# A change to a kernel

A Trainium2 kernel in raw Bass. Each change is traced through the code before it is run; then its result is given, and at the end why.

## The inputs

From the reference program:

~~~python
D_MODEL = 1024
BATCH = 1
SEQ = 512
DEPTH = 1
RET_HEADS = 4
RET_DK = 64
RET_DV = 128
RET_CHUNK = 128
NSA_HEADS = 8
NSA_GROUPS = 2
NSA_HPG = NSA_HEADS // NSA_GROUPS
NSA_DH = 64
CMP_LEN = 32
CMP_STRIDE = 16
CMP_HIDDEN = 128
SLC_LEN = 64
SLC_TOPK = 16
WIN = 512
NSA_QB = 64
D_FF = ((8 * D_MODEL + 3 * 256 - 1) // (3 * 256)) * 256
ROPE_THETA = 10000.0
EPS = 1e-6
NEG = -1e30
FORCE = 1e6
IN_SIZES = (RET_HEADS * RET_DK, RET_HEADS * RET_DK, RET_HEADS * RET_DV, RET_HEADS * RET_DV,
            NSA_HEADS * NSA_DH,
            NSA_GROUPS * NSA_DH, NSA_GROUPS * NSA_DH,
            NSA_GROUPS * NSA_DH, NSA_GROUPS * NSA_DH,
            NSA_GROUPS * NSA_DH, NSA_GROUPS * NSA_DH,
            3 * NSA_HEADS)
IN_COLS = sum(IN_SIZES)
IN_SPLITS = tuple(int(v) for v in np.cumsum(IN_SIZES)[:-1])
MIX_WIDTH = RET_HEADS * RET_DV + NSA_HEADS * NSA_DH
kernel_name = 'hybrid_retention_nsa_block'
_drawn_inputs = setup_inputs
def setup_inputs(seed: int = 0) -> dict:
    key = jax.random.key(seed)
    k = jax.random.split(key, 20)
    def nrm(kk, shape, s):
        return jax.random.normal(kk, shape, jnp.float32) * s
    L, D, DH = DEPTH, D_MODEL, NSA_DH
    return {
        'x': nrm(k[0], (BATCH, SEQ, D), 1.0),
        'c': nrm(k[1], (BATCH, D), 1.0),
        'ln_mix_g': 1.0 + nrm(k[2], (L, D), 0.02),
        'ln_ffn_g': 1.0 + nrm(k[3], (L, D), 0.02),
        'w_ada': nrm(k[4], (L, D, 6 * D), 0.5 * D ** -0.5),
        'b_ada': nrm(k[5], (L, 6 * D), 0.01),
        'w_in': nrm(k[6], (L, D, IN_COLS), D ** -0.5),
        'cmp_pe_k': nrm(k[7], (L, CMP_LEN, DH), 0.02),
        'cmp_w1_k': nrm(k[8], (L, CMP_LEN * DH, CMP_HIDDEN), (CMP_LEN * DH) ** -0.5),
        'cmp_w2_k': nrm(k[9], (L, CMP_HIDDEN, DH), CMP_HIDDEN ** -0.5),
        'cmp_pe_v': nrm(k[10], (L, CMP_LEN, DH), 0.02),
        'cmp_w1_v': nrm(k[11], (L, CMP_LEN * DH, CMP_HIDDEN), (CMP_LEN * DH) ** -0.5),
        'cmp_w2_v': nrm(k[12], (L, CMP_HIDDEN, DH), CMP_HIDDEN ** -0.5),
        'w_out': nrm(k[13], (L, MIX_WIDTH, D), MIX_WIDTH ** -0.5),
        'w_ff_gate': nrm(k[14], (L, D, D_FF), D ** -0.5),
        'w_ff_up': nrm(k[15], (L, D, D_FF), D ** -0.5),
        'w_ff_down': nrm(k[16], (L, D_FF, D), D_FF ** -0.5),
        'ln_final_g': 1.0 + nrm(k[17], (D,), 0.02),
    }
def setup_inputs(seed=0):
    import zlib
    import numpy as np
    out = dict(_drawn_inputs(seed))
    spreads = {}
    factors = {'ln_mix_g': 8.0,
     'ln_ffn_g': 8.0,
     'b_ada': 5.059,
     'cmp_pe_k': 8.0,
     'cmp_w1_k': 4.308,
     'cmp_w2_k': 4.128,
     'cmp_pe_v': 51.091,
     'ln_final_g': 8.009}
    for name, (base, spread) in spreads.items():
        noise = np.random.default_rng([zlib.crc32(name.encode()), seed]).standard_normal(out[name].shape)
        drawn = base * np.exp(spread * noise) if base else spread * noise
        out[name] = jnp.asarray(drawn.astype(out[name].dtype))
    for name, factor in factors.items():
        out[name] = (out[name] * factor).astype(out[name].dtype)
    return out
~~~

## The kernel

This version passes the check below. Parts that the changes do not touch are left out, as marked.

~~~python
from contextlib import ExitStack
import numpy as np
import concourse.bass as bass
from concourse import mybir
F32 = mybir.dt.float32
F32R = mybir.dt.float32r
ALU = mybir.AluOpType
ACT = mybir.ActivationFunctionType
AX = mybir.AxisListType
P = 128
T, D, DFF = 512, 1024, 2816
TT, KT, FT = T // P, D // P, DFF // P
RH, RDK, RDV = 4, 64, 128
NH, NG, HPG, DH = 8, 2, 4, 64
CL, CS, CHID = 32, 16, 128
NC = T // CS - CL // CS + 1
CP = 32
EPS = 1e-6
BIG = 1e30
QSCALE = -(DH ** -0.5)
C_CMP = 2048
C_Q = 1536
C_WIN = 2560
# ... lines 24 to 31 stand in the diff
U0_OUT = U_IN
U0_GU = U0_OUT + U_OUT
U0_DOWN = U0_GU + U_GU
# ... lines 35 to 41 stand in the diff
EARLY = 8
ADA = [1, 0, 2, 4, 3, 5]
ADA_START = 16
# ... lines 45 to 51 stand in the diff
        items += [("early", 4 * q + j) for j in range(4)] + [("w", q)]
    a = ADA_START
# ... lines 54 to 61 stand in the diff
            items.append(("ada", a))
            a += 1
    return items
def block_kernel(nc, x, c, ln_mix_g, ln_ffn_g, w_ada, b_ada, w_in, cmp_pe_k, cmp_w1_k, cmp_w2_k,
# ... lines 66 to 77 left out
    def ada_ops(j):
        return 8 * (j // 2 + 1) - (j + 1) % 2 if j < ADA_START else ADA_OPS + j - ADA_START + 1
    with ExitStack() as ctx:
        KB = 1024
        BASE = 16512
        def at(name, shape, dt, kb):
            return nc.alloc_sbuf_tensor_at(name, shape, dt, offset=BASE + int(kb * KB))
        small_at = [112 * KB + 4128]
        def small(name, shape, dt=F32):
            kb = small_at[0] / KB
            small_at[0] += (4 * int(np.prod(shape[1:])) + 31) // 32 * 32
            return at(name, shape, dt, kb)
# ... lines 90 to 100 left out
        cst = at("cst", [P, K_N], F32, 112)
        R = 122
# ... lines 103 to 107 left out
        QTh = at("QTh", [P, HPG, T], F32R, R)
        QTl = at("QTl", [P, HPG, T], F32R, R + 8)
        KTh = at("KTh", [P, 2, T], F32R, R + 16)
        KTl = at("KTl", [P, 2, T], F32R, R + 20)
# ... lines 112 to 116 left out
        rg = at("rg", [P, TT, RH * RDV], F32, R + 44)
        stage = at("stage", [P, TT, 512], F32, R + 54)
        rot = at("rot", [P, TT, 512], F32, R + 62)
        rt = at("rt", [P, 2, 512], F32, R + 70)
        flat = at("flat", [P, CL * DH], F32, R + 74)
        Pr = at("Pr", [P, 3, T], F32, R + 54)
# ... lines 123 to 128 stand in the diff
        pcT = at("pcT", [P, NG, P], F32, 106)
        tmpo = at("tmpo", [P, T], F32, 107)
        sqj = at("sqj", [P, T], F32, 109)
        wxh = at("wxh", [P, OUT_TAIL, D], F32R, R + 16)
# ... lines 133 to 137 left out
        xb = at("xb", [P, 2, D], F32, R + 76)
        sg = at("sg", [P, 2, T], F32, R + 76)
        h2 = at("h2", [P, 2, 4, P], F32, 108)
        BD = small("BD", [P, NG, HPG * DH])
# ... lines 142 to 149 stand in the diff
        mods = small("mods", [P, 4, KT])
        ones = at("ones", [P, P], F32, R + 52)
        ssq = small("ssq", [P, TT])
        ssq2 = small("ssq2", [P, TT])
# ... lines 154 to 157 left out
        gates = small("gates", [P, TT, 3 * NH])
# ... lines 159 to 164 left out
        ident = cst[:, K_ID:K_ID + P]
        rope = cst[:, K_ROPE:K_ROPE + TT * P].rearrange("p (t n) -> p t n", t=TT)
        cmask = cst[:, K_CMASK:K_CMASK + TT * CP].rearrange("p (t n) -> p t n", t=TT)
        ps = ctx.enter_context(nc.psum_tensor("ps", [P, 8, 512], F32))
        kv_dram = nc.dram_tensor("kv_scratch", (T, 2 * P), F32, kind="Internal").ap()
        def sem(name):
            return ctx.enter_context(nc.semaphore(name))
        raw_in = [sem(f"raw_in{i}") for i in range(RAW)]
        early_in = [sem(f"early_in{i}") for i in range(EARLY)]
        rows_in, biases_in, ident_in, const_in, w1_in, w2_in = sem("rows_in"), sem("biases_in"), sem("ident_in"), sem("const_in"), sem("w1_in"), sem("w2_in")
        bias1_in, bias2_in = sem("bias1_in"), sem("bias2_in")
        gfin_in, decay_in, flat_in = sem("gfin_in"), sem("decay_in"), sem("flat_in")
        x_in = [sem(f"x_in{t}") for t in range(TT)]
        xagain_in, kv_out = sem("xagain_in"), sem("kv_out")
        out_done = [sem(f"out_done{t}") for t in range(TT)]
        w_hi, w_lo, unit_used, ada_used = sem("w_hi"), sem("w_lo"), sem("unit_used"), sem("ada_used")
        ones_set, rowsT, cols_ok, c_silu, mod_sum, mod_read = (sem(n) for n in ("ones_set", "rowsT", "cols_ok", "c_silu", "mod_sum", "mod_read"))
        w_scaled = sem("w_scaled")
        h2b_ok, sqv_done = sem("h2b_ok"), sem("sqv_done")
        h_full = sem("h_full")
        sq_done, xn_done, xT_ps, xT_ok, h_hi, h_lo = (sem(n) for n in ("sq_done", "xn_done", "xT_ps", "xT_ok", "h_hi", "h_lo"))
# ... lines 186 to 191 stand in the diff
        cs_ps, c_pre, c_exp, c_den, c_T, cT_ok, c_o = (sem(n) for n in ("cs_ps", "c_pre", "c_exp", "c_den", "c_T", "cT_ok", "c_o"))
        y_sum, r_s, r_dec, r_y, r_sq, r_norm = (sem(n) for n in ("y_sum", "r_s", "r_dec", "r_y", "r_sq", "r_norm"))
        mixT_ps, mix_hi, mix_lo = (sem(n) for n in ("mixT_ps", "mix_hi", "mix_lo"))
# ... lines 195 to 200 stand in the diff
        def unit(u):
            if u < U0_OUT:
                c0, n = CHUNKS[u // UPC]
                k = 2 * (u % UPC)
# ... lines 205 to 209 left out
            if u < U0_DOWN:
                f, up = divmod(u - U0_GU, 2)
                w = w_ff_up if up else w_ff_gate
                return (w[:, f * P:(f + 1) * P].rearrange("(k p) n -> p k n", p=P),
                        lambda s: s.rearrange("p (k n) -> p k n", k=KT))
# ... lines 215 to 223 stand in the diff
                return wxh[:, k, 0:n], wxl[:, k, 0:n]
            return wh[:, u % SPLIT, 0:n], wl[:, u % SPLIT, 0:n]
        def size(u):
            return 2 * CHUNKS[u // UPC][1] if u < U0_OUT else D
        @block.sync
        def _(sp):
            def refill(n):
                if n >= RAW:
                    kind, j = ring[n - RAW]
                    if kind == "w":
                        sp.wait_ge(w_lo, j + 1)
                    else:
                        sp.wait_ge(ada_used, ada_ops(j))
                kind, j = ring[n]
                slot = n % RAW
                if kind == "w":
                    src, view = unit(j)
                    sp.dma_start(view(raw[:, slot, :]), src).then_inc(raw_in[slot], 16)
# ... lines 242 to 280 left out
        def _(pool):
# ... lines 282 to 305 left out
            for u in range(UNITS):
# ... lines 307 to 314 left out
                if u == 18:
                    pool.wait_ge(mlp1, 1)
                    pool.dma_start(ga2[:, :], b_ada[5 * D:6 * D].partition_broadcast(P)).then_inc(bias2_in, 16)
# ... lines 318 to 321 left out
        def _(a):
# ... lines 323 to 326 left out
                a.wait_ge(act_step, steps[0])
            def wait_used(u):
# ... lines 329 to 337 stand in the diff
                else:
                    a.wait_ge(a_used, u - U0_DOWN + 1)
            def high(u):
                slot, count = place[("w", u)]
                n = size(u)
                a.wait_ge(raw_in[slot], count)
                if U0_GU <= u < U0_GU + SPLIT:
                    wait_used(u - SPLIT - OUT_TAIL)
                elif u >= U0_GU or SPLIT <= u < U0_OUT + SPLIT:
                    wait_used(u - SPLIT)
                if U0_OUT <= u < U0_GU or u >= U0_DOWN:
                    a.wait_ge(w_scaled, u - U0_OUT + 1 if u < U0_GU else U_OUT + u - U0_DOWN + 1)
                a.activation(split(u, n)[0], raw[:, slot, 0:n], ACT.Copy).then_inc(w_hi, 1)
            a.dma_start(cst[:, 0:P], consts[:, 0:P]).then_inc(ident_in, 16)
            a.wait_ge(ones_set, 1)
            for dst, src in ((0, c), (8, ln_mix_g), (16, ln_ffn_g)):
                v = src.rearrange("(r n) -> r n", n=P)
                a.dma_start(rows[dst:dst + v.shape[0], :], v).then_inc(rows_in, 16)
# ... lines 356 to 366 left out
            a.activation(identR[:, :], ident, ACT.Copy).then_inc(consts_r, 1)
            a.wait_ge(const_in, 16)
            a.activation(maskR[:, :], cst[:, K_MASK:K_MASK + P], ACT.Copy).then_inc(consts_r, 1)
            high(0)
            for k in range(KT):
                a.wait_ge(xT_ps, k + 1)
                a.activation(xT[:, k, :], ps[:, k % 4, :], ACT.Copy).then_inc(xT_ok, 1)
            for k in range(KT):
                if k % 2 and k < KT - 1:
                    high(k // 2 + 1)
                a.wait_ge(mod_read, k // 2 + 1)
# ... lines 378 to 380 left out
                a.activation(hf[:, k % 2, :], xT[:, k, :], ACT.Identity, bias=mods[:, 1, k:k + 1],
                             scale=mods[:, 0, k:k + 1]).then_inc(h_full, 1)
                a.wait_ge(h_full, k + 1)
# ... lines 384 to 410 stand in the diff
                    if ch == K_CMP:
                        a.wait_ge(proj_ev, t + 1)
                        a.dma_start(kv_dram[t * P:(t + 1) * P, :], stage[:, t, 0:2 * P]).then_inc(kv_out, 16)
            def load_blocks():
                a.wait_ge(kv_out, 16 * TT)
                a.wait_ge(flat_zero, 1)
                for kv in range(2):
                    for g in range(NG):
                        row = (kv * NG + g) * CP
                        col = (kv * NG + g) * DH
                        src = kv_dram[0:NC * CS, col:col + DH].rearrange("(c l) d -> c l d", l=CS)
                        nxt = kv_dram[CS:(NC + 1) * CS, col:col + DH].rearrange("(c l) d -> c l d", l=CS)
                        dst = flat[row:row + NC, :].rearrange("c (h l d) -> c h l d", h=2, d=DH)
                        a.dma_start(dst[:, 0], src).then_inc(flat_in, 16)
                        a.dma_start(dst[:, 1], nxt).then_inc(flat_in, 16)
# ... lines 426 to 439 stand in the diff
                ins.then_inc(rot_hi, 1)
            for v in range(U_PROJ):
                if v and v % UPC == 0:
                    evacuate(v // UPC - 1)
                if v:
# ... lines 445 to 460 stand in the diff
                b, hd = divmod(n % 16, 8)
                head = hd % NG * HPG + hd // NG
# ... lines 463 to 465 left out
                a.activation(Pr[:, n % 3, 0:w], ps[:, s_bank(n), 0:w], ACT.Exp, bias=mn[:, n % 8:n % 8 + 1], scale=-1.0,
                             accum_out=den[:, i % 2, b, head:head + 1]).then_inc(p_exp, 1)
            def pT_copy(n):
# ... lines 469 to 472 left out
                a.activation(PT[:, n % 2, 0:w], ps[:, 2, 0:w], ACT.Copy).then_inc(pT_ok, 1)
            def mix_high(i):
                a.wait_ge(mixT_ps, i + 1)
                a.activation(hTh[:, :, i * P:(i + 1) * P], ps[:, 6:8, :].rearrange("p b (k q) -> p (b k) q", k=4),
                             ACT.Copy).then_inc(mix_hi, 1)
            def ret_squares(i):
                a.wait_ge(r_y, RH * (i + 1))
                for h in range(RH):
                    ins = a.activation(sqj[:, h * P:(h + 1) * P], ps[:, 7, h * P:(h + 1) * P], ACT.Square,
                                       accum_out=yss[:, h:h + 1])
# ... lines 483 to 494 stand in the diff
                    ret_squares(i - 1)
                if i >= 1 and s == mix_step(i) + 1:
                    mix_high(i - 1)
                if s == 9 and i < TT:
                    a.wait_ge(c_pre, i + 1)
                    a.activation(pc[:, :, :], sc[:, :, :], ACT.Exp, scale=-1.0).then_inc(c_exp, 1)
                if s == 10 and i < TT:
                    a.wait_ge(c_T, i + 1)
                    a.activation(pcT[:, :, :], ps[:, 6, 0:2 * P].rearrange("p (g q) -> p g q", g=NG), ACT.Copy).then_inc(cT_ok, 1)
            a.wait_ge(pv, 16 * TT)
            a.wait_ge(r_norm, TT)
# ... lines 506 to 553 left out
        def _(v_):
# ... lines 555 to 560 left out
            def ada_early(q, ops):
                for o in ops:
# ... lines 563 to 565 left out
                    dst = acc[:, i, 2 * q * P:2 * (q + 1) * P]
                    src = early[:, j % EARLY, 2 * kk * P:2 * (kk + 1) * P]
# ... lines 568 to 572 left out
            def ada(j):
                g, k = divmod(j, KT)
                slot, count = place[("ada", j)]
                if k == 0 and g in (3, 4):
                    d.wait_ge(mod_sum, {3: 4, 4: 6}[g])
                if k == 0 and g == 5:
                    d.wait_ge(mlp1, 1)
                d.wait_ge(raw_in[slot], count)
                dst = acc2[:, :] if g == 5 else acc[:, g % 2, :]
                if k == 0:
                    d.tensor_scalar(dst, raw[:, slot, :], cs[:, k:k + 1], None, ALU.mult).then_inc(ada_used, 1)
                else:
                    d.wait_ge(ada_used, ada_ops(j) - 1)
                    d.scalar_tensor_tensor(dst, raw[:, slot, :], cs[:, k:k + 1], dst, ALU.mult, ALU.add).then_inc(ada_used, 1)
            def mod_columns(n, i, c0, k0, k1, b_off, g_off):
                d.wait_ge(mod_sum, n)
                dst = mods[:, i, k0:k1]
                add = d.tensor_tensor(dst, ps[:, 7, c0:c0 + k1 - k0], cols[:, b_off + k0:b_off + k1], ALU.add)
                if g_off is None:
                    return add
                then(add)
                return d.tensor_tensor(dst, dst, cols[:, g_off + k0:g_off + k1], ALU.mult)
# ... lines 595 to 649 left out
            def rope_chunk(ch, tiles):
                for t in tiles:
                    if TT * ch + t:
                        d.wait_ge(roped, TT * ch + t)
                    d.wait_ge(proj_ev, TT * ch + t + 1)
                    if ch == K_CMP:
                        src = stage[:, t, 2 * P:3 * P].rearrange("p (h x) -> p h x", x=DH)
                        dst = rot[:, t, 0:P].rearrange("p (h x) -> p h x", x=DH)
                        rotate(src, rope[:, t, :], 2, dst).then_inc(roped, 1)
                    elif ch == K_Q:
                        if t == 0:
                            d.wait_ge(rotT, 1)
                        src = stage[:, t, :].rearrange("p (h x) -> p h x", x=DH)
# ... lines 663 to 676 stand in the diff
            def rot_low(n):
# ... lines 678 to 685 stand in the diff
                                                 QTh[:, :, t * P:(t + 1) * P].bitcast(F32), ALU.mult, ALU.subtract)
                ins.then_inc(rot_lo, 1)
            def flat_add(b):
                d.wait_ge(flatT_ps, b + 1)
                for kv in range(2):
                    src = ps[:, 6, :].rearrange("p (j n) -> p j n", j=4)[:, :, kv * 2 * CP:(kv + 1) * 2 * CP]
                    pe_ = cols[:, 56 + 16 * kv + 4 * b:60 + 16 * kv + 4 * b].unsqueeze(2).broadcast_to([P, 4, 2 * CP])
# ... lines 693 to 702 stand in the diff
                d.wait_ge(kc_rot, 1)
                d.wait_ge(ones_set, 3)
                for g in range(NG):
                    for h in range(HPG):
                        ins = d.tensor_copy(BD[CP * h:CP * (h + 1), g, h * DH:(h + 1) * DH],
                                            ps[0:CP, 6, P + g * DH:P + (g + 1) * DH])
# ... lines 709 to 715 stand in the diff
                if v == 8:
                    mod_rows(5, ga1, 0)
                if v == 10:
# ... lines 719 to 734 stand in the diff
                if n >= 8:
                    d.wait_ge(p_exp, n - 7)
# ... lines 737 to 739 left out
            def add_branch(i, b):
# ... lines 741 to 745 left out
                y = mix[:, i % 2, 512:1024]
                d.tensor_tensor(y, y, tmpo[:, :], ALU.add).then_inc(y_sum, 1)
                d.wait_ge(y_sum, 3 * i + b + 1)
# ... lines 749 to 760 stand in the diff
                then(d.tensor_tensor(mnc[:, :], mnc[:, :], gates[:, i, 0:NH], ALU.mult))
                if i == 0:
                    then(d.tensor_scalar(mnc[:, :], mnc[:, :], cst[:, K_VALID:K_VALID + 1], None, ALU.mult))
            def cmp_out(i):
# ... lines 765 to 767 left out
                d.tensor_tensor(heads_view(mix[:, i % 2, 512:1024]), heads_view(ps[:, 7, :]),
                                mnc[:, :].unsqueeze(2).broadcast_to([P, NH, DH]), ALU.mult).then_inc(y_sum, 1)
                d.wait_ge(y_sum, 3 * i + 1)
            def ret_decay(i, h):
# ... lines 772 to 777 left out
                d.tensor_tensor(ats[:, h % 2, 0:w], ps[:, 6, 0:w], decay[:, h, (TT - 1 - i) * P:TT * P], ALU.mult).then_inc(r_dec, 1)
            def ret_var(i):
                d.wait_ge(r_sq, i + 1)
                d.tensor_scalar(yss[:, :], yss[:, :], 1.0 / RDV, EPS, ALU.mult, ALU.add).then_inc(var_ok, 1)
            def ret_norm(i):
# ... lines 783 to 791 stand in the diff
                d.tensor_tensor(hTl[:, :, i * P:(i + 1) * P], ps[:, 6:8, :].rearrange("p b (k q) -> p (b k) q", k=4),
                                hTh[:, :, i * P:(i + 1) * P].bitcast(F32), ALU.subtract).then_inc(mix_lo, 1)
            for n in range(16 * TT + 7):
# ... lines 795 to 810 stand in the diff
                if i >= 1 and s == mix_step(i) + 1:
                    mix_low(i - 1)
# ... lines 813 to 822 left out
            def residual(t):
                d.wait_ge(d_ps, t + 1)
                d.wait_ge(xagain_in, 16 * TT)
                d.tensor_tensor(x1[:, t, :], ps[:, 2 * t:2 * t + 2, :].rearrange("p b n -> p (b n)"), x1[:, t, :], ALU.add).then_inc(x1_ok, 1)
                d.wait_ge(sq2, t + 1)
                d.tensor_scalar(rstd[:, t:t + 1], ssq[:, t:t + 1], 1.0 / D, EPS, ALU.mult, ALU.add).then_inc(var_ok, 1)
# ... lines 829 to 883 left out
        def _(pe):
            mm = pe.matmul
            def product(o, ah_, al_, bh_, bl_, first, last):
                mm(o, ah_, bh_, start=first, stop=False)
                mm(o, ah_, bl_, start=False, stop=False)
                return mm(o, al_, bh_, start=False, stop=last)
# ... lines 890 to 901 left out
            def sum_columns(i, c0, ks):
                for n, k in enumerate(ks):
                    ins = mm(ps[:, 7, c0 + n:c0 + n + 1], acc[:, i, k * P:(k + 1) * P], ones[:, 0:1], start=True, stop=True)
                return ins
            def sum_rows(g, half, bank=7):
                pe.wait_ge(ada_used, ada_ops(KT * (g + 1) - 1))
                src = acc2 if g == 5 else acc[:, g % 2, :]
                mm(ps[:, bank, :], ones[:, :], src[:, half * 512:(half + 1) * 512], start=True, stop=True).then_inc(mod_sum, 1)
            def modulation(q):
                pe.wait_ge(ada_used, 16 * (q + 1))
                if q:
                    pe.wait_ge(mod_read, q)
                sum_columns(0, 4 * q, (2 * q, 2 * q + 1))
                sum_columns(1, 4 * q + 2, (2 * q, 2 * q + 1)).then_inc(mod_sum, 1)
            pe.wait_ge(ones_set, 2)
            modulation(0)
            def flat_transposes(b):
# ... lines 919 to 922 left out
                for j in range(4):
                    ins = pe.transpose(ps[:, 6, j * P:(j + 1) * P], flat[:, (4 * b + j) * P:(4 * b + j + 1) * P], ident)
                ins.then_inc(flatT_ps, 1)
# ... lines 926 to 939 stand in the diff
            for v in range(U_PROJ):
                ch, q = divmod(v, UPC)
                n = CHUNKS[ch][1]
                pe.wait_ge(w_lo, v + 1)
                bh, bl = (w.rearrange("p (k n) -> p k n", k=2) for w in split(v, 2 * n))
                for t in range(TT):
                    if v < UPC - 1 and t == TT // 2:
                        modulation(q + 1)
                    if ch and q == 0:
                        pe.wait_ge(proj_ev, TT * (ch - 1) + t + 1)
                    for kk in range(2):
# ... lines 951 to 953 left out
                        tok = slice(t * P, (t + 1) * P)
                        ins = product(ps[:, t, 0:n], hTh[:, k, tok], hTl[:, k, tok], bh[:, kk, :], bl[:, kk, :], k == 0, k == KT - 1)
# ... lines 956 to 962 stand in the diff
                if v == 7:
                    pe.wait_ge(mod_read, 4)
                    sum_rows(2, 0)
                if v == 9:
                    pe.wait_ge(mod_read, 5)
                    sum_rows(2, 1)
                if v == 13:
                    pe.wait_ge(flatT_ok, 4)
                    pe.wait_ge(w1_in, 32)
                    pe.wait_ge(mod_read, 6)
# ... lines 973 to 977 left out
                if v == 14:
                    pe.wait_ge(mlp1_silu, 1)
                    pe.wait_ge(w2_in, 32)
                    for kv in range(2):
                        for g in range(NG):
# ... lines 983 to 1008 stand in the diff
                product(o, QTh[g0:g1, h, qs], QTl[g0:g1, h, qs], KTh[g0:g1, b, 0:w], KTl[g0:g1, b, 0:w], True, False)
                mm(ps[:, s_bank(n), i * P:w], identR[:, :], maskR[:, :], start=False, stop=True).then_inc(s_ps, 1)
            def transposes(n):
                i = n // 16
                pe.wait_ge(p_exp, n + 1)
# ... lines 1014 to 1030 left out
            def cmp_scores(i):
                if i == 0:
                    pe.wait_ge(kcT_lo, 1)
                    pe.wait_ge(mod_read, 8)
# ... lines 1035 to 1045 stand in the diff
                if h == 0:
                    pe.wait_ge(cT_ok, i + 1)
                if RH * i + h:
# ... lines 1049 to 1053 left out
            def ret_values(i, h):
                pe.wait_ge(r_dec, RH * i + h + 1)
                pe.wait_ge(proj_ev, TT * K_RV + (1 if i == 0 else TT))
                if h == 0:
                    pe.wait_ge(y_sum, 3 * i + 1)
                for j in range(i + 1):
                    ins = mm(ps[:, 7, h * P:(h + 1) * P], ats[:, h % 2, j * P:(j + 1) * P], rv[:, j, h * P:(h + 1) * P],
# ... lines 1061 to 1087 stand in the diff
                    scores(n)
                if 3 <= n <= 16 * TT + 2:
# ... lines 1090 to 1101 stand in the diff
                    mix_transposes(i - 1)
                if s == 8 and i < TT:
                    cmp_scores(i)
# ... lines 1105 to 1199 left out
def shape_constants():
# ... lines 1201 to 1212 left out
    end = np.arange(CP) * CS + CL - 1
    seen = (end[None, :] <= np.arange(T)[:, None]) & (np.arange(CP) < NC)[None, :]
# ... lines 1215 to 1220 stand in the diff
    diff = (TT - 1 - x[None, :] // P) * P + x[None, :] % P - q[:, None]
    dec = np.where(diff[None] >= 0, np.exp(log_g[:, None, None] * np.maximum(diff, 0)[None]), 0.0)
# ... lines 1223 to 1245 left out
~~~

## The check

Each version is built for the chip and then run in the instruction-level simulator with its race detector on. The run must end, and the outputs must be finite and agree with the reference within bounds. A version can fail by a data race, a semaphore race, a deadlock, NaN or inf, wrong values, a read of memory that it has not written, or a refusal by the build. The simulator fills memory that was never written with NaN and refuses most reads of bytes that still belong to an earlier tile. The race detector takes semaphore waits and drains, with what follows from them, as order. Queue order serves between TensorE's matmuls and transposes, except in the row-tile case below; on another engine it does not order a compute instruction's write after an earlier compute instruction's read, whatever the distance. It also counts as data races, when nothing orders them, two engines on one PSUM bank and 32-partition quadrant, reads included; two matmuls from different row tiles of one tiling mode into one bank and quadrant; and two Pool instructions in which different Q7 cores both read or both write the same 16 partitions, the cores being counted from each operand's start partition. A wait on an engine's compute instruction covers its earlier compute instructions. Most reads of SBUF or PSUM bytes last written under another tensor's name are refused, padding included.

## Change 1, to the kernel above

~~~diff
--- before.py
+++ after.py
@@ -24,8 +24,8 @@
 C_RQK = 0
 C_RV = 512
 C_RG = 1024
-CHUNKS = [(C_CMP, 512), (C_Q, 512), (C_WIN, 280), (C_RQK, 512), (C_RG, 512), (C_RV, 512)]
-K_CMP, K_Q, K_WIN, K_RQK, K_RG, K_RV = range(6)
+CHUNKS = [(C_CMP, 512), (C_Q, 512), (C_RQK, 512), (C_WIN, 280), (C_RV, 512), (C_RG, 512)]
+K_CMP, K_Q, K_RQK, K_WIN, K_RV, K_RG = range(6)
 UPC = 4
 U_PROJ = UPC * K_RV
 U_IN, U_OUT, U_GU, U_DOWN = UPC * len(CHUNKS), KT, 2 * FT, FT
@@ -35,7 +35,9 @@
 UNITS = U0_DOWN + U_DOWN
 OUT_TAIL = KT // 2
 DOWN_TAIL = 3
-RV_STEPS = 16
+LATE_STEPS = 2 * TT * UPC
+THREE = 36
+assert THREE % 6 == 0 and THREE > LATE_STEPS
 OUT_STEPS = (39, 41, 43, 51)
 SPLIT = 4
 RAW = 7
@@ -45,7 +47,8 @@
 ADA_LATE = 5 * KT
 ADA_OPS = 4 * ADA_START
 K_ID, K_MASK, K_ROPE, K_CMASK, K_VALID, K_CROPE = 0, 128, 256, 768, 896, 900
-K_N = 1028
+K_GROUP = 1028
+K_N = 1030
 def stream():
     items = []
     for q in range(UPC):
@@ -54,8 +57,8 @@
     for u in range(3, UNITS):
         if u > 3:
             items.append(("w", u))
-        if u <= U_PROJ:
-            upto = ADA_START - (-(ADA_LATE - ADA_START) * (u - 2) // (U_PROJ - 2))
+        if u <= U_PROJ + 2:
+            upto = ADA_START - (-(ADA_LATE - ADA_START) * (u - 2) // U_PROJ)
         else:
             upto = min(KT * len(ADA), a + 2)
         while a < upto:
@@ -123,6 +126,8 @@
         PT = at("PT", [P, 2, T], F32, R + 60)
         mix = at("mix", [P, 2, D], F32, R + 64)
         ats = at("ats", [P, 2, T], F32, R + 72)
+        stage_w = at("stage_w", [P, TT, P], F32, R + 74)
+        rot_w = at("rot_w", [P, TT, P], F32, R + 44)
         decay = at("decay", [P, RH, T], F32, R + 76)
         sc = at("sc", [P, NH, CP], F32, 104)
         pc = at("pc", [P, NH, CP], F32, 105)
@@ -142,8 +147,8 @@
         w2 = small("w2", [P, 2, DH])
         identR = small("identR", [P, P], F32R)
         maskR = small("maskR", [P, P], F32R)
-        KCh = small("KCh", [P, CP], F32R)
-        KCl = small("KCl", [P, CP], F32R)
+        KCh = small("KCh", [P, NG, CP], F32R)
+        KCl = small("KCl", [P, NG, CP], F32R)
         rows = at("rows", [P, P], F32, 108)
         cols = small("cols", [P, 88])
         cs = small("cs", [P, KT])
@@ -186,6 +191,7 @@
         proj_ev, roped, rotT, rot_hi, rot_lo = (sem(n) for n in ("proj_ev", "roped", "rotT", "rot_hi", "rot_lo"))
         flat_zero, flatT_ps, flatT_ok, mlp1, mlp1_silu, mlp2, kc_rot, bd_ok, kcT, kcT_hi, kcT_lo = (
             sem(n) for n in ("flat_zero", "flatT_ps", "flatT_ok", "mlp1", "mlp1_silu", "mlp2", "kc_rot", "bd_ok", "kcT", "kcT_hi", "kcT_lo"))
+        late_ps, rg_ok = sem("late_ps"), sem("rg_ok")
         consts_r, var_ok, rstd_ok = sem("consts_r"), sem("var_ok"), sem("rstd_ok")
         N_X, N_RET, N_X1, N_X2 = 1, 2, 2 + TT, 2 + 2 * TT
         s_ps, s_min, p_exp, p_T, pT_ok, pv = (sem(n) for n in ("s_ps", "s_min", "p_exp", "p_T", "pT_ok", "pv"))
@@ -195,6 +201,7 @@
         o_ps, x1_ok, sq2, xb_ok, xbT, h2_ok, h2_hi, h2_lo = (sem(n) for n in ("o_ps", "x1_ok", "sq2", "xb_ok", "xbT", "h2_ok", "h2_hi", "h2_lo"))
         gate_ps, up_ps, sg_ok, act_ok, a_hi, a_lo, a_used = (sem(n) for n in ("gate_ps", "up_ps", "sg_ok", "act_ok", "a_hi", "a_lo", "a_used"))
         d_ps, x2_ok, sq3, y_ok = (sem(n) for n in ("d_ps", "x2_ok", "sq3", "y_ok"))
+        gates_ok = sem("gates_ok")
         y_ps, y_scaled = sem("y_ps"), sem("y_scaled")
         dve_step, act_step = sem("dve_step"), sem("act_step")
         block = ctx.enter_context(nc.Block())
@@ -215,9 +222,9 @@
             f = u - U0_DOWN
             return w_ff_down[f * P:(f + 1) * P, :], lambda s: s
         def mix_step(i):
-            return 6 if i == 1 else 5
+            return 5 if i == TT - 1 else 6
         def s_bank(n):
-            return n % 2 if n < RV_STEPS + 2 else (0, 1, 3)[n % 3]
+            return n % 2 if n < THREE else (0, 1, 3)[n % 3]
         def split(u, n):
             if U0_OUT + KT - OUT_TAIL <= u < U0_GU:
                 k = u - U0_OUT - KT + OUT_TAIL
@@ -329,9 +336,10 @@
                 if u < U_PROJ:
                     a.wait_ge(unit_used, u + 1)
                 elif u < U0_OUT:
-                    a.wait_ge(o_ps, (TT - 1) * K_RV + TT)
+                    c_, q = divmod(u - U_PROJ, UPC)
+                    a.wait_ge(late_ps, TT * UPC * c_ + (TT - 1) * UPC + q + 1)
                 elif u < U0_GU:
-                    a.wait_ge(unit_used, u + 1 - UPC)
+                    a.wait_ge(unit_used, u + 1 - (U_IN - U_PROJ))
                 elif u < U0_DOWN:
                     f, up = divmod(u - U0_GU, 2)
                     a.wait_ge(up_ps if up else gate_ps, f + 1)
@@ -384,27 +392,28 @@
                 a.activation(hTh[:, k, :], hf[:, k % 2, :], ACT.Copy).then_inc(h_hi, 1)
             def evacuate(ch, tiles=range(TT)):
                 for t in tiles:
-                    if ch == K_RV or t < TT - 1:
+                    if ch >= K_RV:
+                        a.wait_ge(late_ps, (TT * (ch - K_RV) + t + 1) * UPC)
+                    elif t < TT - 1:
                         a.wait_ge(o_ps, (TT - 1) * ch + t + 1)
                     else:
                         a.wait_ge(unit_used, UPC * (ch + 1))
+                    if K_CMP < ch < K_RV:
+                        a.wait_ge(roped, TT * (ch - 1) + t + 1)
                     if ch == K_CMP:
                         a.activation(stage[:, t, 0:384], ps[:, t, 0:384], ACT.Copy)
                         ins = a.activation(V[:, t, 0, :], ps[:, t, 384:512], ACT.Copy)
                     elif ch == K_Q:
-                        a.wait_ge(roped, t + 1)
                         a.wait_ge(kv_out, 16 * TT)
                         ins = a.activation(stage[:, t, :], ps[:, t, :], ACT.Copy)
                     elif ch == K_WIN:
-                        a.wait_ge(roped, TT + t + 1)
-                        a.activation(stage[:, t, 0:P], ps[:, t, 0:P], ACT.Copy)
+                        a.activation(stage_w[:, t, :], ps[:, t, 0:P], ACT.Copy)
                         a.activation(V[:, t, 1, :], ps[:, t, P:2 * P], ACT.Copy)
                         ins = a.activation(gates[:, t, :], ps[:, t, 2 * P:2 * P + 3 * NH], ACT.Tanh, scale=0.5)
                     elif ch == K_RQK:
-                        a.wait_ge(roped, 2 * TT + t + 1)
                         ins = a.activation(stage[:, t, :], ps[:, t, :], ACT.Copy)
                     elif ch == K_RG:
-                        ins = a.activation(rg[:, t, :], ps[:, t, :], ACT.Silu)
+                        ins = a.activation(rg[:, t, :], ps[:, 3, :], ACT.Tanh, scale=0.5)
                     else:
                         ins = a.activation(rv[:, t, :], ps[:, 3, :], ACT.Copy)
                     ins.then_inc(proj_ev, 1)
@@ -426,14 +435,14 @@
             def rot_high(n):
                 a.wait_ge(rotT, n + 1)
                 src = ps[:, 4 + n % 2, :]
-                if n == 0 or n == 5:
-                    ins = a.activation(KTh[:, n // 5, :], src, ACT.Copy)
+                if n == 0 or n == 9:
+                    ins = a.activation(KTh[:, n // 9, :], src, ACT.Copy)
                 elif n < 5:
                     t = n - 1
                     ins = a.activation(QTh[:, :, t * P:(t + 1) * P], src.rearrange("p (h q) -> p h q", h=HPG),
                                        ACT.Copy, scale=QSCALE)
                 else:
-                    t = n - 6
+                    t = n - 5
                     v = src.rearrange("p (h q) -> p h q", h=4)
                     a.activation(rqT[:, :, t * P:(t + 1) * P], v[:, 0:2], ACT.Copy)
                     ins = a.activation(rkT[:, :, t * P:(t + 1) * P], v[:, 2:4], ACT.Copy, scale=RDK ** -0.5)
@@ -445,16 +454,15 @@
                     high(v + 3)
                 if v == 5:
                     load_blocks()
-                for n in {7: [0], 10: [1, 2], 12: [3, 4], 15: [5], 18: [6, 7], 19: [8, 9]}.get(v, []):
+                for n in {7: [0], 10: [1, 2], 12: [3, 4], 14: [5, 6]}.get(v, []):
                     rot_high(n)
                 if v == 14:
                     a.wait_ge(mlp1, 1)
                     a.activation(hs[:, :, :], ps[:, 7, 0:4 * CP].rearrange("p (i n) -> p i n", i=2), ACT.Silu).then_inc(mlp1_silu, 1)
-                if v == 18:
-                    a.wait_ge(kcT, 1)
-                    a.activation(KCh[:, :], ps[:, 7, 0:CP], ACT.Copy).then_inc(kcT_hi, 1)
-            evacuate(K_RG)
+            evacuate(K_WIN)
             high(U_PROJ + 3)
+            rot_high(7)
+            rot_high(8)
             def exp(n):
                 i = n // 16
                 w = (i + 1) * P
@@ -483,12 +491,22 @@
                 ins.then_inc(r_sq, 1)
             for n in range(16 * TT + 7):
                 i, s = divmod(n, 16)
-                if n % 4 == 0 and 4 <= n <= RV_STEPS:
-                    evacuate(K_RV, [n // 4 - 1])
+                if n % UPC == 0 and UPC <= n <= LATE_STEPS:
+                    ch, t = divmod(n // UPC - 1, TT)
+                    evacuate(K_RV + ch, [t])
                 if 1 <= n <= 16 * TT:
                     exp(n - 1)
                 if 3 <= n <= 16 * TT + 2:
                     pT_copy(n - 3)
+                if n == 2:
+                    a.wait_ge(kcT, 1)
+                    for g in range(NG):
+                        ins = a.activation(KCh[:, g, :], ps[:, 7, 0:CP], ACT.Copy, scale=cst[:, K_GROUP + g:K_GROUP + g + 1])
+                    ins.then_inc(kcT_hi, 1)
+                if n == 4:
+                    rot_high(9)
+                if 14 <= n < 14 + UPC:
+                    high(U_PROJ + UPC + n - 14)
                 if n - 1 in OUT_STEPS:
                     high(U0_OUT + OUT_STEPS.index(n - 1))
                 if s == 1 and i >= 1:
@@ -663,14 +681,12 @@
                         dst = rot[:, t, :].rearrange("p (h g x) -> p g h x", g=NG, x=DH)
                         rotate(src, rope[:, t, :], NH, dst, lambda z: z.rearrange("p (g h) x -> p g h x", g=NG)).then_inc(roped, 1)
                     elif ch == K_WIN:
-                        if t == 0:
-                            d.wait_ge(rotT, 5)
-                        src = stage[:, t, 0:P].rearrange("p (h x) -> p h x", x=DH)
-                        dst = rot[:, t, 0:P].rearrange("p (h x) -> p h x", x=DH)
+                        src = stage_w[:, t, :].rearrange("p (h x) -> p h x", x=DH)
+                        dst = rot_w[:, t, :].rearrange("p (h x) -> p h x", x=DH)
                         rotate(src, rope[:, t, :], 2, dst).then_inc(roped, 1)
                     else:
                         if t == 0:
-                            d.wait_ge(rotT, 6)
+                            d.wait_ge(rotT, 5)
                         src = stage[:, t, :].rearrange("p (h x) -> p h x", x=DH)
                         dst = rot[:, t, :].rearrange("p (h x) -> p h x", x=DH)
                         rotate(src, rope[:, t, :], NH, dst).then_inc(roped, 1)
@@ -678,8 +694,8 @@
                 d.wait_ge(rotT, n + 1)
                 d.wait_ge(rot_hi, n + 1)
                 src = ps[:, 4 + n % 2, :]
-                if n == 0 or n == 5:
-                    ins = d.tensor_tensor(KTl[:, n // 5, :], src, KTh[:, n // 5, :].bitcast(F32), ALU.subtract)
+                if n == 0 or n == 9:
+                    ins = d.tensor_tensor(KTl[:, n // 9, :], src, KTh[:, n // 9, :].bitcast(F32), ALU.subtract)
                 else:
                     t = n - 1
                     ins = d.scalar_tensor_tensor(QTl[:, :, t * P:(t + 1) * P], src.rearrange("p (h q) -> p h q", h=HPG), QSCALE,
@@ -693,10 +709,8 @@
                     ins = d.tensor_tensor(flatT[:, 4 * b:4 * b + 4, kv * 2 * CP:(kv + 1) * 2 * CP], src, pe_, ALU.add)
                 ins.then_inc(flatT_ok, 1)
             def compressed():
-                d.wait_ge(proj_ev, TT * 3)
-                d.tensor_scalar(gates[:, :, :], gates[:, :, :], 0.5, 0.5, ALU.mult, ALU.add)
                 d.wait_ge(mlp2, 1)
-                d.wait_ge(roped, TT * K_WIN + 2)
+                d.wait_ge(roped, TT * (K_RQK + 1))
                 kc = ps[0:CP, 6, 0:P].rearrange("p (g x) -> p g x", g=NG)
                 rotate(kc, cst[0:CP, K_CROPE:K_CROPE + P], NG, kcr[:, :].rearrange("p (g x) -> p g x", g=NG),
                        parts=CP).then_inc(kc_rot, 1)
@@ -709,7 +723,7 @@
                 ins.then_inc(bd_ok, 1)
             d.wait_ge(const_in, 16)
             for v in range(U_PROJ):
-                for n in {7: [0], 10: [1, 2], 12: [3, 4], 15: [5]}.get(v, []):
+                for n in {7: [0], 10: [1, 2], 12: [3, 4]}.get(v, []):
                     rot_low(n)
                 if 9 <= v <= 12:
                     flat_add(v - 9)
@@ -719,16 +733,12 @@
                     mod_rows(6, ga1, 1)
                 if v == 15:
                     compressed()
-                if v == 16:
+                if v == 15:
                     mod_columns(7, 2, 32, 0, KT, 48, 16).then_inc(mod_read, 1)
-                if v == 18:
-                    d.wait_ge(kcT_hi, 1)
-                    d.tensor_tensor(KCl[:, :], ps[:, 7, 0:CP], KCh[:, :].bitcast(F32), ALU.subtract).then_inc(kcT_lo, 1)
-                if 4 <= v and v // UPC - 1 <= K_RQK and v % UPC < 2:
+                if 4 <= v and v % UPC < 2:
                     rope_chunk(v // UPC - 1, (0, 1) if v % UPC == 0 else (2, 3))
                 for j in ada_after.get(v + 3, []):
                     ada(j)
-            mod_columns(8, 3, 40, 0, KT, 40, None).then_inc(mod_read, 1)
             def row_min(n):
                 w = (n // 16 + 1) * P
                 d.wait_ge(s_ps, n + 1)
@@ -749,12 +759,14 @@
             def cmp_scores(i):
                 d.wait_ge(cs_ps, i + 1)
                 for g in range(NG):
-                    ins = d.tensor_tensor(sc[:, g * HPG:(g + 1) * HPG, :], ps[:, 6 + g, 0:P].rearrange("p (h n) -> p h n", h=HPG),
+                    ins = d.tensor_tensor(sc[:, g * HPG:(g + 1) * HPG, :],
+                                          ps[:, 6, 0:2 * P].rearrange("p (h g n) -> p g h n", h=HPG, g=NG)[:, g],
                                           cmask[:, i, :].unsqueeze(1).broadcast_to([P, HPG, CP]), ALU.add)
                 then(ins)
                 then(d.tensor_reduce(mnc[:, :], sc[:, :, :], AX.X, ALU.min))
                 d.tensor_tensor(sc[:, :, :], sc[:, :, :], mnc[:, :].unsqueeze(2).broadcast_to([P, NH, CP]), ALU.subtract).then_inc(c_pre, 1)
             def cmp_gates(i):
+                d.wait_ge(gates_ok, 1)
                 d.wait_ge(c_exp, i + 1)
                 then(d.tensor_reduce(mnc[:, :], pc[:, :, :], AX.X, ALU.add))
                 then(d.reciprocal(mnc[:, :], mnc[:, :]))
@@ -783,9 +795,8 @@
                 d.wait_ge(rstd_ok, N_RET + i)
                 then(d.tensor_tensor(heads_view(tmpo[:, :], RH), heads_view(ps[:, 7, :], RH),
                                      yss[:, :].unsqueeze(2).broadcast_to([P, RH, RDV]), ALU.mult))
-                if i == 0:
-                    d.wait_ge(proj_ev, TT * (K_RG + 1))
-                d.tensor_tensor(mix[:, i % 2, 0:512], tmpo[:, :], rg[:, i, :], ALU.mult).then_inc(r_norm, 1)
+                d.wait_ge(rg_ok, i + 1)
+                d.scalar_tensor_tensor(mix[:, i % 2, 0:512], tmpo[:, :], 0.5, rg[:, i, :], ALU.mult, ALU.mult).then_inc(r_norm, 1)
                 d.wait_ge(r_norm, i + 1)
             def mix_low(i):
                 d.wait_ge(mix_hi, i + 1)
@@ -795,16 +806,34 @@
                 i, s = divmod(n, 16)
                 if n < 16 * TT:
                     row_min(n)
-                if 2 <= n < 2 + KT:
-                    ada(ADA_LATE + n - 2)
-                if n == RV_STEPS + 4:
+                if n < 2:
+                    rope_chunk(K_WIN, (2 * n, 2 * n + 1))
+                if n == 2:
+                    d.wait_ge(proj_ev, TT * K_RV)
+                    d.tensor_scalar(gates[:, :, :], gates[:, :, :], 0.5, 0.5, ALU.mult, ALU.add).then_inc(gates_ok, 1)
+                    d.wait_ge(kcT_hi, 1)
+                    for g in range(NG):
+                        ins = d.scalar_tensor_tensor(KCl[:, g, :], ps[:, 7, 0:CP], cst[:, K_GROUP + g:K_GROUP + g + 1],
+                                                     KCh[:, g, :].bitcast(F32), ALU.mult, ALU.subtract)
+                    ins.then_inc(kcT_lo, 1)
+                if n == 4:
+                    rot_low(9)
+                if n == 5:
+                    mod_columns(8, 3, 40, 0, KT, 40, None).then_inc(mod_read, 1)
+                if 3 <= n < 3 + KT:
+                    ada(ADA_LATE + n - 3)
+                if UPC * (TT + 1) <= n <= LATE_STEPS and n % UPC == 0:
+                    t = n // UPC - TT - 1
+                    d.wait_ge(proj_ev, TT * K_RG + t + 1)
+                    d.scalar_tensor_tensor(rg[:, t, :], rg[:, t, :], 1.0, ps[:, 3, :], ALU.add, ALU.mult).then_inc(rg_ok, 1)
+                if n == 2 * 16 + 4:
                     mod_rows(9, ga2, 0)
                     mod_rows(10, ga2, 1, bank=6)
                 if n in OUT_STEPS:
                     scale_unit(U0_OUT + OUT_STEPS.index(n))
                 if s == 1 and i >= 1:
                     ret_var(i - 1)
-                if s == 2 and i >= 1:
+                if i >= 1 and s == (5 if i == 1 else 2):
                     ret_norm(i - 1)
                 if s == 4 and i >= 1:
                     add_branch(i - 1, 2)
@@ -926,14 +955,15 @@
             def rot_transposes(n):
                 if n >= 2:
                     pe.wait_ge(rot_hi, n - 1)
-                    pe.wait_ge(rot_lo, min(n - 1, 6))
-                if n == 0 or n == 5:
-                    pe.wait_ge(roped, TT if n == 0 else 3 * TT)
+                    pe.wait_ge(rot_lo, min(n - 1, 5))
+                if n == 0 or n == 9:
+                    pe.wait_ge(roped, TT if n == 0 else 4 * TT)
                     for t in range(TT):
-                        ins = pe.transpose(ps[:, 4 + n % 2, t * P:(t + 1) * P], rot[:, t, 0:P], ident)
+                        src = rot[:, t, 0:P] if n == 0 else rot_w[:, t, :]
+                        ins = pe.transpose(ps[:, 4 + n % 2, t * P:(t + 1) * P], src, ident)
                 else:
-                    t = n - 1 if n < 5 else n - 6
-                    pe.wait_ge(roped, (TT if n < 5 else 3 * TT) + t + 1)
+                    t = (n - 1) % 4
+                    pe.wait_ge(roped, (TT if n < 5 else 2 * TT) + t + 1)
                     for h in range(4):
                         ins = pe.transpose(ps[:, 4 + n % 2, h * P:(h + 1) * P], rot[:, t, h * P:(h + 1) * P], ident)
                 ins.then_inc(rotT, 1)
@@ -956,7 +986,7 @@
                     if q == UPC - 1 and t < TT - 1:
                         ins.then_inc(o_ps, 1)
                 ins.then_inc(unit_used, 1)
-                for m in {6: [0], 9: [1, 2], 11: [3, 4], 14: [5], 17: [6, 7], 18: [8, 9]}.get(v, []):
+                for m in {6: [0], 9: [1, 2], 11: [3, 4], 13: [5, 6], 15: [7, 8]}.get(v, []):
                     rot_transposes(m)
                 if 8 <= v <= 11:
                     flat_transposes(v - 8)
@@ -983,26 +1013,24 @@
                             ins = mm(ps[0:CP, 6, kv * P + g * DH:kv * P + (g + 1) * DH], hs[:, kv, g * CP:(g + 1) * CP], w2[:, kv, :],
                                      start=True, stop=True)
                     ins.then_inc(mlp2, 1)
-                if v == 15:
                     pe.wait_ge(ada_used, ada_ops(4 * KT - 1))
                     sum_columns(1, 32, range(KT)).then_inc(mod_sum, 1)
-                if v == 17:
+                if v == 15:
                     pe.wait_ge(kc_rot, 1)
                     pe.wait_ge(mod_read, 7)
                     pe.transpose(ps[:, 7, 0:CP], kcr[:, :], ident[0:CP, 0:CP]).then_inc(kcT, 1)
-                if v == U_PROJ - 1:
-                    pe.wait_ge(kcT_lo, 1)
-                    pe.wait_ge(ada_used, ada_ops(5 * KT - 1))
-                    sum_columns(0, 40, range(KT)).then_inc(mod_sum, 1)
             def scores(n):
                 i = n // 16
                 b, hd = divmod(n % 16, 8)
                 h, g = divmod(hd, 2)
                 w = (i + 1) * P
-                if n == RV_STEPS + 4:
-                    pe.wait_ge(proj_ev, TT * (K_RV + 1))
+                if n == THREE + 2:
+                    pe.wait_ge(rg_ok, TT)
                 elif n >= 2:
-                    pe.wait_ge(p_exp, n - 1 if n < RV_STEPS + 4 else n - 2)
+                    pe.wait_ge(p_exp, n - 1 if n < THREE + 2 else n - 2)
+                if n == 8:
+                    pe.wait_ge(rot_hi, 10)
+                    pe.wait_ge(rot_lo, 6)
                 g0, g1 = g * DH, (g + 1) * DH
                 qs = slice(i * P, (i + 1) * P)
                 o = ps[:, s_bank(n), 0:w]
@@ -1035,11 +1063,9 @@
                 else:
                     pe.wait_ge(mix_lo, i)
                 qs = slice(i * P, (i + 1) * P)
-                for g in range(NG):
-                    g0, g1 = g * DH, (g + 1) * DH
-                    for h in range(HPG):
-                        ins = product(ps[:, 6 + g, h * CP:(h + 1) * CP], QTh[g0:g1, h, qs], QTl[g0:g1, h, qs],
-                                      KCh[g0:g1, :], KCl[g0:g1, :], True, True)
+                for h in range(HPG):
+                    ins = product(ps[:, 6, h * NG * CP:(h + 1) * NG * CP], QTh[:, h, qs], QTl[:, h, qs],
+                                  KCh[:, :, :].rearrange("p g n -> p (g n)"), KCl[:, :, :].rearrange("p g n -> p (g n)"), True, True)
                 ins.then_inc(cs_ps, 1)
             def ret_scores(i, h):
                 p0 = (h % 2) * RDK
@@ -1061,27 +1087,30 @@
                              start=j == 0, stop=j == i)
                 ins.then_inc(r_y, 1)
             def mix_transposes(i):
-                if i == 0:
+                if i == 1:
                     pe.wait_ge(mod_read, 10)
                 pe.wait_ge(y_sum, 3 * (i + 1))
                 pe.wait_ge(r_norm, i + 1)
                 for k in range(KT):
                     ins = pe.transpose(ps[:, 6 + k // 4, (k % 4) * P:(k % 4 + 1) * P], mix[:, i % 2, k * P:(k + 1) * P], ident)
                 ins.then_inc(mixT_ps, 1)
-            def rv_piece(t, q):
+            def late_piece(c_, t, q):
+                u = U_PROJ + UPC * c_ + q
                 if t == 0:
-                    pe.wait_ge(w_lo, U_PROJ + q + 1)
-                elif q == 0:
-                    pe.wait_ge(proj_ev, TT * K_RV + t)
-                bh, bl = (w.rearrange("p (k n) -> p k n", k=2) for w in split(U_PROJ + q, D))
+                    pe.wait_ge(w_lo, u + 1)
+                if q == 0 and c_ + t:
+                    if c_ and t:
+                        pe.wait_ge(rg_ok, t)
+                    else:
+                        pe.wait_ge(proj_ev, TT * K_RV + TT * c_ + t)
+                bh, bl = (w.rearrange("p (k n) -> p k n", k=2) for w in split(u, D))
                 tok = slice(t * P, (t + 1) * P)
                 for kk in range(2):
                     k = 2 * q + kk
                     ins = product(ps[:, 3, :], hTh[:, k, tok], hTl[:, k, tok], bh[:, kk, :], bl[:, kk, :], k == 0, k == KT - 1)
-                if q == UPC - 1:
-                    ins.then_inc(o_ps, 1)
+                ins.then_inc(late_ps, 1)
             pe.wait_ge(proj_ev, TT * K_RV)
-            pe.wait_ge(rot_hi, 10)
+            pe.wait_ge(rot_hi, 9)
             for n in range(16 * TT + 4):
                 i, s = divmod(n, 16)
                 if n < 16 * TT:
@@ -1090,12 +1119,18 @@
                     transposes(n - 3)
                 if n >= 4:
                     values(n - 4)
-                if n < RV_STEPS:
-                    rv_piece(*divmod(n, UPC))
+                if n < LATE_STEPS:
+                    late_piece(n // UPC // TT, n // UPC % TT, n % UPC)
+                if n == 3:
+                    rot_transposes(9)
+                if n == 4:
+                    pe.wait_ge(kcT_lo, 1)
+                    pe.wait_ge(ada_used, ada_ops(5 * KT - 1))
+                    sum_columns(0, 40, range(KT)).then_inc(mod_sum, 1)
                 if s == 0 and i >= 1:
                     ret_values(i - 1, RH - 1)
-                if n == RV_STEPS + 4:
-                    pe.wait_ge(r_norm, 1)
+                if n == 2 * 16 + 4:
+                    pe.wait_ge(r_norm, 2)
                     sum_rows(5, 0)
                     sum_rows(5, 1, bank=6)
                 if i >= 1 and s == mix_step(i):
@@ -1215,6 +1250,8 @@
     m = np.where(seen, 0.0, BIG).astype(np.float32)
     k[:, K_CMASK:K_CMASK + TT * CP] = m.reshape(TT, P, CP).transpose(1, 0, 2).reshape(P, TT * CP)
     k[:, K_VALID] = (q >= CL - 1)
+    for g in range(NG):
+        k[:, K_GROUP + g] = (q // DH == g)
     k[0:CP, K_CROPE:K_CROPE + P] = rope_rows(end)
     log_g = np.log(1.0 - 2.0 ** (-5.0 - np.arange(RH)))
     x = np.arange(T)
~~~

### Trace

1. Hunks in order.
- CHUNKS becomes CMP, Q, RQK, WIN, RV, RG; `U_PROJ` falls from 20 to 16.
- `LATE_STEPS` = 32 and `THREE` = 36.
- `K_N` becomes 1030.
- `stream()` spreads adas over u <= 18.
- `stage_w` goes at R+74, `rot_w` at R+44.
- KCh and KCl double in size.
- New semaphores are `late_ps`, `rg_ok`, `gates_ok`.
- `mix_step` and `s_bank` change.
- `wait_used` and `evacuate` follow the late chunks.
- `rot_high`, `rot_low` and `rot_transposes` are renumbered, with WIN keys at n = 9.
- ACT loop: kcT_hi at n=2, rot_high(9) at n=4, `high(20..23)` at n=14..17.
- DVE loop: WIN rope at n=0,1, gates and KCl at n=2, late adas at n=3..10, rg products at n=20..32.
- PE: compressed scores pair both groups in bank 6, `late_piece` runs in bank 3, second ada rows at n=36.
- Host constants gain K_GROUP.

2. Constants space. cst takes 1030*4 = 4120 bytes; smalls start at 4128. No overlap. KCh and KCl add 256 bytes to the smalls, which must end before R = 122 KB. The printed smalls sum to 2048+512*3+256*2+352+32+128+32+32+384 = 5056 of 6112 bytes. The rest is left out, so no total can be formed, and this stays open.

3. `stage_w` takes 2 KB, R+74 to R+76, over `flat` and `ats[:,1,:]`. Is flat still being read? Its last transposes are at PE v=11. ACT writes stage_w for t=0 after `o_ps` >= 3*3+1 = 10, which PE gives at v=15. Ordered. ats comes later: DVE's `rot_low(9)` waits `rotT` 10, PE's transposes 9 wait `roped` 16, so the stage_w reads are finished.

4. `rot_w` lies over `rg[:,0,:]`. ACT first writes rg at n=20. ACT's `rot_high(9)` at n=4 waited `rotT` 10, which covers PE's reads of rot_w. This closes.

5. Projection-time handshakes. Evacuating RQK (ch=2) waits `roped` 5..8, from the Q rope. WIN (ch=3) waits 9..12, supplied at DVE v=12,13. PE v=13 runs transposes 5 and 6, needing `roped` 9 and 10, `rot_hi` 4 and 5, `rot_lo` 4 and 5. ACT and DVE supply the splits 3 and 4 at v=12. PE v=15 runs 7 and 8, needing `roped` 11, 12 and `rot_hi` 6, 7, from ACT v=14. No cycle among these.

6. Bank 7 at v=14. PE waits `mlp1_silu`, then sums columns 32..39. DVE v=15 reads them and raises `mod_read` 7, which PE awaits before transposing kcr. At n=2 ACT reads bank 7, then DVE after `kcT_hi`; PE writes it again at n=4 after `kcT_lo`. Serialized.

7. Bank 5 at n=3: transposes 9 need `roped` 16 from DVE n=1. `scores(8)` waits `rot_hi` 10 and `rot_lo` 6. `if n == 4: rot_high(9)` on ACT and rot_low(9) on DVE meet this before n=8. The bank `values` uses is left out.

8. Bank 3: late_piece for n=4 waits `proj_ev` 17, from ACT's evacuation at n=4 after `late_ps` 4. For RG, n=20 waits `rg_ok` 1 only at t=1 (c_=1, t=1 is n=20): DVE makes it at n=20 once ACT raises `proj_ev` 21. Those counts match.

9. Now the raw ring: does every refill find its slot freed in time? The formula at u=18 gives upto = 16 + 24*16/16 = 40. After that `upto = min(KT * len(ADA), a + 2)`: u=19 gives 42, u=20 gives 44, u=21 gives 46, u=22 gives 48. The ring continues, with relative positions:
 0 w19, 1 ada40, 2 ada41, 3 w20, 4 ada42, 5 ada43, 6 w21, 7 ada44, 8 ada45, 9 w22, 10 ada46, 11 ada47.
`refill(n)` waits for the consumer of `ring[n - RAW]`, RAW = 7, and for a weight that is `sp.wait_ge(w_lo, j + 1)`.
- ada44 (7) waits w19: `w_lo` 20. `high(U_PROJ + 3)` is high(19), before the loop. Available.
- ada45 (8) waits ada40, used at DVE n=3. Available.
- w22 (9) waits ada41, used at n=4. Available.
- ada46 (10) waits w20 (3): `w_lo` 21.

10. When is w20 split? ACT's highs are 0; 1..3 in the xT loop; `high(v + 3)` for v=1..15, giving 4..18; then 19. The next is `if 14 <= n < 14 + UPC: high(U_PROJ + UPC + n - 14)`, so high(20) is ACT's n=14. The low part of unit 20 subtracts the high part, so `w_lo` 21 cannot come before it.

11. When does DVE need ada46? `if 3 <= n < 3 + KT: ada(ADA_LATE + n - 3)` gives ada(46) at n=9, and `ada` does `d.wait_ge(raw_in[slot], count)` with the count of that very item. DVE stops at n=9, with row_min done for 0..9 only.

12. Can ACT still reach n=14? In its queue, n=11 to 14 run exp(10) to exp(13) ahead of `high(20)`. exp(n) takes `bias=mn[:, n % 8:n % 8 + 1]`, the minimum that DVE's row_min(n) makes. The wait line in `exp` is left out, but the bias is DVE data, and s_min is the semaphore for it. exp(10) therefore needs row_min(10), which is behind ada(46) on DVE's in-order queue. ACT stops at n=11. The cycle: DVE n=9 -> SP refill of ada46 -> `w_lo` 21 -> ACT n=14 -> row_min(10) -> DVE.

13. Could the distance be miscounted? w20 to ada46 spans w20, ada42, ada43, w21, ada44, ada45, w22, ada46: seven positions. "early" items have their own buffers and semaphores and lie before u=3, so they cannot alter this distance. The older layout had the same item pattern one unit group later: ada46 fell behind w22, split before the loop at v=19. The postponement of high(20) to n=14 is what breaks it.

14. Remaining places, briefly. Compressed scores contract over 128 partitions with K_GROUP-masked KCh, giving columns (h, g, n); DVE's view "p (h g n) -> p g h n" matches. rg holds tanh(x/2), then (tanh+1)*x, and `ret_norm` multiplies by 0.5, which is silu. Values look right.

15. Weighing: the slot cycle holds on every schedule and is met within the first sixteen loop steps. The smalls space is only a possibility. The forecast is a hang, with DVE waiting for the ada46 tile, SP for `w_lo` and ACT for a row minimum.

Verdict before the run: it deadlocks (chance of passing: 4 in 100).

### Result

The version deadlocked.

~~~text
DeadlockException: Deadlock detected!
simulate(): machine quiescent with 14 timeline(s) still parked — deadlock:
  Core 0: ACT waits for DVE, DVE waits for SP, SP waits for PL, PL waits for ACT.
  Core 0: ACT is stuck at I-1074 (EventSemaphore, just before kernel.py:474): s_min (Sem178) is 10 and must be >= 11. DVE I-2454 (TensorReduce, kernel.py:747) would add 1, but comes 3 instructions after I-2450, where DVE is stuck; 53 more instructions would add to it.
  Core 0: DVE is stuck at I-2450 (EventSemaphore, just before kernel.py:604): raw_in4 (Sem104) is 112 and must be >= 128. SP I-260 (DMACopy, kernel.py:252) would add 16, but SP is stuck at it; 10 more instructions would add to it.
  Core 0: SP is stuck at I-260 (DMACopy, kernel.py:252): w_lo (Sem137) is 20 and must be >= 21. PL I-514 (TensorTensor, kernel.py:306) would add 1, but PL is stuck at it; 77 more instructions would add to it.
  Core 0: PL is stuck at I-514 (TensorTensor, kernel.py:306): w_hi (Sem136) is 20 and must be >= 21. ACT I-1101 (Activation, kernel.py:358) would add 1, but comes 18 i
~~~

## Trying a fix

Steps 9 to 12 found it: DVE's `raw_in4` 112 of 128 is ada46, SP's `w_lo` 20 of 21 and PL's `w_hi` 20 await `high(20)`, and ACT's `s_min` 10 is exp(10). Separately, `mix_step(TT)` became 6, so step 71, outside `range(16 * TT + 7)`, would hold the last mix split.

~~~diff
--- before.py
+++ after.py
@@ -61,5 +61,5 @@
             upto = ADA_START - (-(ADA_LATE - ADA_START) * (u - 2) // U_PROJ)
         else:
-            upto = min(KT * len(ADA), a + 2)
+            upto = KT * len(ADA)
         while a < upto:
             items.append(("ada", a))
@@ -223,5 +223,5 @@
             return w_ff_down[f * P:(f + 1) * P, :], lambda s: s
         def mix_step(i):
-            return 5 if i == TT - 1 else 6
+            return 5 if i >= TT - 1 else 6
         def s_bank(n):
             return n % 2 if n < THREE else (0, 1, 3)[n % 3]
~~~

All eight late adas now follow w19: ada46 reuses w19's slot, split before the loop, ada47 reuses ada40's, and w20 to w23 reuse slots of ada41 to ada44, used by n=7. From w23 on, ring positions stay. With `mix_step(TT)` 5 again, `mix_high(3)` and `mix_low(3)` run at n=70. Left-out SP lines keyed to ring items, and races that the hang hid, remain the risk. Chance of passing: 77 in 100.

The patched version passed the check.

The run confirms that the patched version ends with outputs in bounds; it was not run on a chip. The stream line cures the deadlock but gives up interleaving: w20 to w22 load behind all late adas. Starting those at n=12 in DVE's loop is another place to mend, not run. Both hunks ran together, so neither is proven alone; the `mix_step` one rests on the printed loop bounds.

## Why change 1 failed

A load into a shared ring may not wait for a release that lies behind that load's own consumer; this comes from the code's waits and in-order queues, so a chip would hang too. In the first kernel ada46 depended on high(22), done at v=19, before the loop. The second rule: the step `mix_step(i) + 1` of ACT and DVE must fall inside their loops for i=4 too, as n=70 did in the first kernel. PE's step `mix_step(4)`, n=69, lies past its `range(16 * TT + 4)` even there, so PE's last mix transposes rest on left-out lines.

The trace in hindsight. Steps 9 to 12 decided it. One phrase is false: step 13 puts the older item pattern one unit group later, but it lay two units later (ada40 after w21 instead of w19); its w22 and its conclusion are right. Step 12 leaves Pool out of its cycle, though step 10 relies on it for the low part. Step 12's `s_min` wait and step 10's low split rested on left-out lines; the message settles both. Step 1 lists `mix_step`, but no later step traces i=4, so the skipped mix_high(3) and mix_low(3) were missed, and step 14's "Values look right" holds only for the expressions that it names; the patched version gives 5 there and reaches them at n=70. Step 2's doubt about the smalls' space is settled by the patched version, which keeps the same layout and passed.

To carry over. When splits or loads that share one ring of slots are moved later, find the item RAW places back for each load and check that its release does not depend on the consumer of that load. When a step function feeds a loop with a short tail, evaluate it at the last index too.
